# A change to a kernel

A Trainium2 kernel in Tile for eight cores. Each change is traced through the code before it is run; then its result is given, and at the end why.

## The inputs

From the reference program:

~~~python
D_MODEL = 1024
BATCH = 1
SEQ = 1024
DEPTH = 1
CHUNK = 64
CONV_WIDTH = 512
CONV_GROUPS = 8
CONV_TAPS = 3
N_HEADS = 8
HEAD_DIM = 64
ATTN_WIDTH = N_HEADS * HEAD_DIM
D_FF = 4 * D_MODEL
Q_BLOCK = 128
N_MOD = 6
EPS = 1e-6
IN_COLS = 3 * CONV_WIDTH + 3 * ATTN_WIDTH + 2 * D_MODEL
kernel_name = "hybrid_shortconv_stickbreaking_block"
_drawn_inputs = setup_float32
def setup_float32(seed: int = 0) -> dict:
    key = jax.random.key(0)
    ks = jax.random.split(key, 16)
    f32 = jnp.float32
    L, D = DEPTH, D_MODEL
    def nrm(k, shape, fan_in):
        return jax.random.normal(k, shape, f32) * (fan_in ** -0.5)
    def gain(k):
        return 1.0 + 0.05 * jax.random.normal(k, (L, D), f32)
    return {
        "x": jax.random.normal(ks[0], (BATCH, SEQ, D), f32),
        "c": jax.random.normal(ks[1], (BATCH, D), f32),
        "w_ada": nrm(ks[2], (L, D, N_MOD * D), D) * 0.5,
        "b_ada": 0.01 * jax.random.normal(ks[3], (L, N_MOD * D), f32),
        "g_pre_mix": gain(ks[4]),
        "g_post_mix": gain(ks[5]),
        "g_pre_mlp": gain(ks[6]),
        "g_post_mlp": gain(ks[7]),
        "w_in": nrm(ks[8], (L, D, IN_COLS), D),
        "conv_w": nrm(ks[9], (L, CONV_TAPS, CONV_WIDTH), CONV_TAPS),
        "w_proj_conv": nrm(ks[10], (L, CONV_WIDTH, D), CONV_WIDTH),
        "w_proj_attn": nrm(ks[11], (L, ATTN_WIDTH, D), ATTN_WIDTH),
        "w_out": nrm(ks[12], (L, D, D), D),
        "w_mlp_in": nrm(ks[13], (L, D, D_FF), D),
        "w_mlp_out": nrm(ks[14], (L, D_FF, D), D_FF),
    }
def setup_float32(seed=0):
    import zlib
    import numpy as np
    out = dict(_drawn_inputs(seed))
    spreads = {}
    factors = {'b_ada': 3.55, 'g_post_mlp': 2.777}
    for name, (base, spread) in spreads.items():
        noise = np.random.default_rng([zlib.crc32(name.encode()), seed]).standard_normal(out[name].shape)
        drawn = base * np.exp(spread * noise) if base else spread * noise
        out[name] = __import__('jax').numpy.asarray(drawn.astype(out[name].dtype))
    for name, factor in factors.items():
        out[name] = (out[name] * factor).astype(out[name].dtype)
    return out
def setup_inputs():
    return {k: jnp.asarray(v).astype(jnp.bfloat16) for k, v in setup_float32(0).items()}
~~~

## The kernel

This version passes the check below. Parts that the changes do not touch are left out, as marked.

~~~python
from contextlib import ExitStack
import numpy as np
from concourse import mybir, bass
import concourse.tile as tile
from concourse.libnrt import PhysicalAddress, get_dma_mask_from_physical, logical_to_physical_core_id
ACT = mybir.ActivationFunctionType
ALU = mybir.AluOpType
AX = mybir.AxisListType
BF = mybir.dt.bfloat16
F32 = mybir.dt.float32
ET = mybir.EngineType
G8 = [list(range(8))]
SH = ("core_a", "core_b", "hbm")
EPS = 1e-6
NEG = 30000.0
# ... lines 16 to 18 left out
        "w_ada": (None, SH, None),
        "c": (None, SH),
        "conv_w": (None, None, SH),
    }
def _consts():
    j = np.arange(128)[:, None]
    m = np.arange(128)[None, :]
    ident = (j == m).astype(np.float32)
    ntri = -(j >= m).astype(np.float32)
    nones = -np.ones((128, 128), np.float32)
    mask = np.where(j >= m, -NEG, 0.0).astype(np.float32)
    return np.concatenate([ident, ntri, nones, mask], axis=1).astype(mybir.dt.np(BF))
def _parity():
    r = np.arange(8)[:, None] % 2
    return np.repeat(r, 128, axis=1).astype(np.float32).astype(mybir.dt.np(BF))
def kernel(tc, ins, outs):
    nc = tc.nc
    x_in = ins["x"][0]
    out = outs[0][0]
    pid = nc.partition_id()
    es = ExitStack()
    with es:
        sb = es.enter_context(tc.sbuf_pool(name="sb", bufs=1))
        ps = es.enter_context(tc.psum_pool(name="ps", bufs=1))
        es1 = ExitStack()
        s1 = es1.enter_context(tc.sbuf_pool(name="s1", bufs=1))
        es.enter_context(tc.manual_schedule(engines={ET.PE, ET.Activation, ET.DVE, ET.Pool, ET.SP}))
        def mm_tile(name):
            return ps.tile([128, 512], F32, name=name, tag="mm", bufs=2)
        def zz_tile(name):
            return ps.tile([128, 512], F32, name=name, tag="zz", bufs=4)
        def tp_tile(name):
            return ps.tile([128, 8, 128], BF, name=name, tag="tp", bufs=1)
        def acc_tile(name):
            return ps.tile([128, 512], F32, name=name, tag="acc", bufs=1)
        def small(name, n=1, dt=F32):
            return sb.tile([128, n], dt, name=name)
        xr = sb.tile([128, 1024], BF, name="xr")
        nc.sync.dma_start(out=xr[:], in_=x_in)
        cT = small("cT", 1, BF)
        nc.scalar.dma_start(out=cT[:], in_=ins["c"][:, :].rearrange("b p -> p b"))
        wada = s1.tile([128, 6144], BF, name="wada")
        wa_in = ins["w_ada"][0]
        nc.scalar.dma_start(out=wada[:, 0:2048], in_=wa_in[:, 0:2048])
        cst = sb.tile([128, 512], BF, name="cst")
        ctab = nc.inline_tensor(_consts(), name="consts_tab")
        ptab = nc.inline_tensor(_parity(), name="parity_tab")
        nc.sync.dma_start(out=cst[:], in_=ctab[:])
        ident = cst[:, 0:128]
        ntri = cst[:, 128:256]
        nones = cst[:, 256:384]
        maskb = cst[:, 384:512]
        prm = s1.tile([128, 128], BF, name="prm")
        nc.vector.memset(prm[:], 0.0)
        prm2 = s1.tile([128, 128], BF, name="prm2")
        nc.vector.memset(prm2[:], 0.0)
        w_in = ins["w_in"][0]
        wraw = s1.tile([128, 8, 640], BF, name="wraw")
        gates = []
        def wcol(s):
            d = nc.sync.dma_start(out=wraw[:, :, 64 * s:64 * s + 64], in_=w_in[:, bass.ds(pid * 64 + 512 * s, 64)].rearrange("(k p) n -> p k n", p=128))
            while gates:
                after(d, gates.pop(), "gate")
        wcol(3)
        nc.sync.dma_start(out=prm[0:48, :], in_=ins["b_ada"][0].rearrange("(j p) -> j p", p=128))
        nc.sync.dma_start(out=prm[48:56, :], in_=ins["g_pre_mix"][0].rearrange("(j p) -> j p", p=128))
        wcol(4)
        wcol(2)
        wcol(5)
        chain = []
        def hold():
            gates.append(nc.gpsimd.nop())
        def after(d, inst, why):
            tc.add_manual_dep(d.ins, inst.ins.name, mybir.DependencyInfo(mybir.DependencyClass.Sync, mybir.DependencyReason.DATA), reason=why)
        def bulk(dst, src):
            d = nc.sync.dma_start(out=dst, in_=src)
            while gates:
                after(d, gates.pop(), "gate")
            if len(chain) >= 2:
                after(d, chain[-2], "throttle")
# ... lines 99 to 108 stand in the diff
        hTb = s1.tile([128, 8, 4, 128], BF, name="hTb")
        tG = sb.tile([128, 8, 2, 128], BF, name="tG")
# ... lines 111 to 126 stand in the diff
        xp = tp_tile("xp")
        xT = s1.tile([128, 8, 128], BF, name="xT")
        for k in range(8):
            nc.tensor.transpose(xp[:, k, :], xh[:, k * 128:(k + 1) * 128], ident)
        nc.vector.tensor_copy(xT[:, 0:4, :], xp[:, 0:4, :])
        nc.scalar.copy(xT[:, 4:8, :], xp[:, 4:8, :])
        msA = small("msA", 16)
        nc.vector.tensor_copy(msA[:], mpA[:, 0:16])
        prmT_ps = mm_tile("prmT_ps")
        nc.tensor.matmul(prmT_ps[:, 0:128], lhsT=prm[:], rhs=ident, start=True, stop=True)
        prmT = small("prmT", 128)
        nc.vector.tensor_copy(prmT[:], prmT_ps[:, 0:128])
        cs = ExitStack()
        cc = cs.enter_context(tc.collective(replica_groups=G8, shared_outs=[mgA[:], hTa[:], hTb[:], mgB[:], tG[:], Ec[:], Ea[:]], sems=7))
        sA, sXa, sXb, sB, sC, sAt, sG = cc.sems
        iA = cc.remote_dma_broadcast_einops(mgA[:], msA[:], remote_sem=sA, repeat="R p f -> S p R f")
        iXa = cc.remote_dma_broadcast_einops(hTa[:].rearrange("p r k t -> p r (k t)"), xT[:, 0:4, :].rearrange("p k t -> p (k t)"), remote_sem=sXa, repeat="R p f -> S p R f")
        iXb = cc.remote_dma_broadcast_einops(hTb[:].rearrange("p r k t -> p r (k t)"), xT[:, 4:8, :].rearrange("p k t -> p (k t)"), remote_sem=sXb, repeat="R p f -> S p R f")
        hold()
        cc.wait_inc(sA, iA, acquire=[mgA[:]])
        keep_warm(12)
        def mod_sum(mg, lo, n, nm):
            md = small("md" + nm, n)
            nc.vector.tensor_reduce(md[:], mg[:].rearrange("p r j -> p j r"), axis=AX.X, op=ALU.add)
            nc.vector.tensor_tensor(md[:], md[:], prmT[:, lo:lo + n], ALU.add)
            return md
        md1 = mod_sum(mgA, 0, 16, "a")
        gs1 = small("gs1", 8)
        nc.vector.scalar_tensor_tensor(gs1[:], md1[:, 8:16], 1.0, prmT[:, 48:56], ALU.add, ALU.mult)
        sh1 = small("sh1", 8, BF)
        nc.vector.tensor_copy(sh1[:], md1[:, 0:8])
# ... lines 158 to 166 stand in the diff
            wscale(k, 128, 384, act=(k % 4 == 2))
        dsp = small("dsp")
        nc.scalar.activation(dsp[:], mhalf[:], ACT.Softplus)
        wcol(0)
        wcol(1)
        nc.sync.dma_start(out=wraw[:, :, 384:640], in_=w_in[:, bass.ds(pid * 256 + 3072, 256)].rearrange("(k p) n -> p k n", p=128))
        nc.sync.dma_start(out=prm2[0:8, :], in_=ins["g_pre_mlp"][0].rearrange("(j p) -> j p", p=128))
        nc.sync.dma_start(out=prm2[8:16, :], in_=ins["g_post_mix"][0].rearrange("(j p) -> j p", p=128))
        nc.sync.dma_start(out=prm2[16:24, :], in_=ins["g_post_mlp"][0].rearrange("(j p) -> j p", p=128))
        for i in range(2):
            nc.sync.dma_start(out=prm2[32:35, 64 * i:64 * i + 64], in_=ins["conv_w"][0])
        nc.sync.dma_start(out=prm2[36:37, :], in_=ptab[bass.ds(pid, 1), :])
        bulk(wada[:, 2048:4096], wa_in[:, 2048:4096])
        bulk(wada[:, 4096:6144], wa_in[:, 4096:6144])
        wpc = sb.tile([128, 4, 1024], BF, name="wpc")
        wpa = sb.tile([128, 4, 1024], BF, name="wpa")
        wo = sb.tile([128, 8, 1024], BF, name="wo")
        for dst, nm in ((wpc, "w_proj_conv"), (wpa, "w_proj_attn")):
            for h in range(2):
                bulk(dst[:, 2 * h:2 * h + 2, :], ins[nm][0][256 * h:256 * (h + 1), :].rearrange("(s p) n -> p s n", p=128))
        for h in range(4):
            bulk(wo[:, 2 * h:2 * h + 2, :], ins["w_out"][0][256 * h:256 * (h + 1), :].rearrange("(k p) n -> p k n", p=128))
        w1 = ins["w_mlp_in"][0]
        w2 = ins["w_mlp_out"][0]
        NG = 8
        wis, wos = [], []
        def load_group(g, pool, bufs):
            a = pool.tile([128, 8, 512], BF, name="wi", tag="w8", bufs=bufs)
            b = pool.tile([128, 4, 1024], BF, name="wmo", tag="w8", bufs=bufs)
            for h in range(2):
                bulk(a[:, 4 * h:4 * h + 4, :], w1[512 * h:512 * (h + 1), g * 512:(g + 1) * 512].rearrange("(k p) n -> p k n", p=128))
            for h in range(2):
                bulk(b[:, 2 * h:2 * h + 2, :], w2[g * 512 + 256 * h:g * 512 + 256 * (h + 1), :].rearrange("(k p) n -> p k n", p=128))
            wis.append(a)
# ... lines 201 to 211 stand in the diff
            nc.vector.tensor_copy(bias[:, gs[0]:gs[-1] + 1], pb[:, gs[0]:gs[-1] + 1])
        def hx(k, c):
            t = hTa if k < 4 else hTb
            return t[:, 4 * c:4 * c + 4, k % 4, :]
        def proj(p, g, c, ks):
            for k in ks:
                nc.tensor.matmul(p[:], lhsT=wt[:, k, g * 128:(g + 1) * 128], rhs=hx(k, c), start=(k == 0), stop=(k == 7))
        qT = s1.tile([64, 1024], BF, name="qT")
        kT = s1.tile([64, 1024], BF, name="kT")
        vT = s1.tile([128, 1024], BF, name="vT")
        vN = s1.tile([128, 8, 128], BF, name="vN")
        bS = s1.tile([128, 512], BF, name="bS")
        uS = s1.tile([128, 1024], BF, name="uS")
        vc = s1.tile([128, 514], BF, name="vc")
        nc.vector.memset(vc[0:64, 0:2], 0.0)
        H = [slice(0, 512), slice(512, 1024)]
# ... lines 228 to 238 stand in the diff
            nc.vector.tensor_scalar(vT[64:128, H[c]], p2[c][64:128, :], bias[64:128, 2:3], None, ALU.add)
        for c in range(2):
            proj(p1[c], 1, c, range(4, 8))
            nc.scalar.activation(qT[:, H[c]], p1[c][64:128, :], ACT.Identity, bias=bq[64:128, :], scale=0.125)
            proj(p2[c], 2, c, range(4, 8))
            nc.vector.tensor_scalar(kT[:, H[c]], p2[c][0:64, :], bias[0:64, 2:3], None, ALU.add)
# ... lines 245 to 275 stand in the diff
                nc.tensor.matmul(mpB[:, j:j + 1], lhsT=wada[:, (16 + j) * 128:(17 + j) * 128], rhs=cT[:], start=True, stop=True)
            nc.vector.tensor_copy(msB[:], mpB[:, 0:32])
            incs["B"] = cc.remote_dma_broadcast_einops(mgB[:], msB[:], remote_sem=sB, repeat="R p f -> S p R f")
            cc.wait_inc(sB, incs["B"], acquire=[mgB[:]])
        p0 = [None, None]
# ... lines 281 to 295 stand in the diff
            yb = s1.tile([128, 512], BF, name="yb")
            nc.vector.tensor_scalar(ya[:], vc[:, 2:514], prmT2[:, 34:35], None, ALU.mult)
            nc.vector.scalar_tensor_tensor(yb[:], vc[:, 1:513], prmT2[:, 33:34], ya[:], ALU.mult, ALU.add)
            nc.vector.scalar_tensor_tensor(ya[:], vc[:, 0:512], prmT2[:, 32:33], yb[:], ALU.mult, ALU.add)
            nc.vector.tensor_tensor(yb[:], ya[:], bS[:], ALU.mult)
            for c in range(2):
                P = slice(64 * c, 64 * c + 64)
                nc.vector.tensor_scalar(oC[0:64, H[c]], yb[P, :], m_even[P, :], None, ALU.mult)
# ... lines 304 to 313 stand in the diff
                if n == 0:
                    pgs[c, i] = mm_tile("pg")
                proj(pgs[c, i], 3 + i, c, range(2 * n, 2 * n + 2))
                if n == 3:
                    tanhs.append((c, i))
                    if phase["exp"]:
                        flush_tanh()
            return run
        def flush_tanh():
            while tanhs:
                c, i = tanhs.pop(0)
                nc.scalar.activation(tg[:, 4 * c:4 * c + 4, i, :], pgs[c, i][:].rearrange("p (s t) -> p s t", s=4), ACT.Tanh, bias=bg[:, i:i + 1], scale=0.5)
# ... lines 326 to 342 stand in the diff
            for h in range(2):
                p = mm_tile("pv")
# ... lines 345 to 352 stand in the diff
                if fillers:
# ... lines 354 to 361 stand in the diff
            p = zz_tile("pz")
            lo = qlo(i, c)
            diag = i >= 4 * c
            nc.tensor.matmul(p[:, lo:512], lhsT=kT[:, i * 128:(i + 1) * 128], rhs=qT[:, c * 512 + lo:(c + 1) * 512], start=True, stop=not diag)
            if diag:
                nc.tensor.matmul(p[:, lo:lo + 128], lhsT=ident, rhs=maskb, start=False, stop=True)
            s = s1.tile([128, 512], BF, name="sp", tag="sp", bufs=8)
            nc.scalar.activation(s[:, lo:512], p[:, lo:512], ACT.Softplus)
            zs[i, c], sp[i, c] = p, s
            last = 4 * c + 3
            if i == last - 1:
                Ss[i, c] = sp[last, c]
            elif i < last - 1:
                S = s1.tile([128, 512], BF, name="S", tag="S", bufs=6)
                l1, l2 = qlo(i + 1, c), qlo(i + 2, c)
                if l2 > l1:
                    nc.vector.tensor_copy(S[:, l1:l2], sp[i + 1, c][:, l1:l2])
                nc.vector.tensor_tensor(S[:, l2:512], Ss[i + 1, c][:, l2:512], sp[i + 1, c][:, l2:512], ALU.add)
                Ss[i, c] = S
        def tri(i, c):
            p = zs[i, c]
            lo = qlo(i, c)
            last = 4 * c + 3
            nc.tensor.matmul(p[:, lo:512], lhsT=ntri, rhs=sp[i, c][:, lo:512], start=False, stop=(i == last), skip_group_check=True)
            if i < last:
                l1 = qlo(i + 1, c)
                nc.tensor.matmul(p[:, l1:512], lhsT=nones, rhs=Ss[i, c][:, l1:512], start=False, stop=True, skip_group_check=True)
            a = s1.tile([128, 512], BF, name="aT", tag="aT", bufs=4)
            nc.scalar.activation(a[:, lo:512], p[:, lo:512], ACT.Exp)
            ats[i, c] = a
        def av(i, c):
            lo = qlo(i, c)
            if i == 4 * c + 3:
                po[c] = acc_tile("po")
                nc.tensor.matmul(po[c][:], lhsT=zcol[:], rhs=cst[:], start=True, stop=False)
            nc.tensor.matmul(po[c][:, lo:512], lhsT=vN[:, i, :], rhs=ats[i, c][:, lo:512], start=False, stop=(i == 0))
            if i == 0:
                nc.vector.tensor_copy(oS[:, H[c]], po[c][:])
# ... lines 400 to 436 stand in the diff
        flush_tanh()
        cc.wait_inc(sC, incs["C"], acquire=[Ec[:]])
        cc.wait_inc(sAt, iAt, acquire=[Ea[:]])
        iG = cc.remote_dma_broadcast_einops(tG[:].rearrange("p r i t -> p r (i t)"), tg[:].rearrange("p s i t -> p s (i t)"), remote_sem=sG, rearrange="R p S f -> S p R f")
        cc.wait_inc(sG, iG, acquire=[tG[:]])
# ... lines 442 to 452 stand in the diff
        for g in range(2, 7):
            load_group(g, s2, 10)
        def ymm(E, w, h):
            p = zz_tile("py")
            for m in range(4):
                for s in range(4):
                    nc.tensor.matmul(p[:, m * 128:(m + 1) * 128], lhsT=w[:, s, (4 * h + m) * 128:(4 * h + m + 1) * 128], rhs=E[:, s, :], start=(s == 0), stop=(s == 3))
            return p
        m1 = s2.tile([128, 2, 512], BF, name="m1")
        m2 = s2.tile([128, 2, 512], BF, name="m2")
        mT = s2.tile([128, 8, 128], BF, name="mT")
        pyc = [ymm(Ec2, wpc, h) for h in range(2)]
        pya = [ymm(Ea2, wpa, h) for h in range(2)]
        def r3(ap):
            return ap.rearrange("p (k t) -> p k t", k=4)
        def gate(h, i):
            return tG[:, 4 * i + 2 * h:4 * i + 2 * h + 2, :, :].rearrange("p r j t -> p (r j) t")
        for h in range(2):
            nc.vector.scalar_tensor_tensor(r3(m1[:, h, :]), gate(h, 0), 1.0, r3(pyc[h][:]), ALU.add, ALU.mult)
        for h in range(2):
            nc.vector.scalar_tensor_tensor(r3(m2[:, h, :]), gate(h, 1), 1.0, r3(pya[h][:]), ALU.add, ALU.mult)
# ... lines 474 to 491 stand in the diff
        def sqc(h):
            nc.scalar.activation(jk[:], um[:, H[h]], ACT.Square, scale=1.0 / 32.0, accum_out=sqC[:, h:h + 1])
        def umf(h):
            nc.vector.tensor_tensor(um[:, H[h]], pm[h][:], r1[:, H[h]], ALU.mult)
        def sqb(h):
            nc.vector.scalar_tensor_tensor(jk2[:], um[:, H[h]], 2.0 / 1024.0, xr[:, H[h]], ALU.mult, ALU.mult, accum_out=sqB[:, h:h + 1])
# ... lines 498 to 506 stand in the diff
        nc.gpsimd.tensor_tensor(rm[:], sA_[:], mhalf[:], ALU.pow)
        nc.vector.tensor_tensor(tB[:], sqB[:, 0:1], sqB[:, 1:2], ALU.add)
# ... lines 509 to 521 stand in the diff
            for k in range(4 * h, 4 * h + 4):
                nc.tensor.transpose(hp[h][:, k, :], xh2[:, k * 128:(k + 1) * 128], ident)
            for k in range(4 * h, 4 * h + 4):
                if h == 1:
# ... lines 526 to 583 stand in the diff
~~~

## The check

Each version is built for the chip and then run in the instruction-level simulator with its race detector on. The run must end, and the outputs must be finite and agree with the reference within bounds. A version can fail by a data race, a semaphore race, a deadlock, NaN or inf, wrong values, a read of memory that it has not written, or a refusal by the build. The simulator fills memory that was never written with NaN and refuses most reads of bytes that still belong to an earlier tile. Tile gives a tile its slot at its first write; tiles of one tag take their slots in the order in which the code first writes them, while other ready work may be reordered; a deadlock over slots is found when the kernel is built.

## Change 1, to the kernel above

~~~diff
--- before.py
+++ after.py
@@ -99,10 +99,10 @@
             chain.append(d)
         mhalf = small("mhalf")
         nc.gpsimd.memset(mhalf[:], -0.5)
-        def rsqrt(r, m):
-            e = sb.tile([128, 1], F32, name="rse", tag="rse", bufs=4)
-            nc.gpsimd.tensor_scalar(e[:], m[:], EPS, None, ALU.add)
-            nc.gpsimd.tensor_tensor(r[:], e[:], mhalf[:], ALU.pow)
+        zcol = small("zcol", 128, BF)
+        nc.vector.memset(zcol[:], 0.0)
+        ones = small("ones", 128, BF)
+        nc.gpsimd.memset(ones[:], 1.0)
         mgA = sb.tile([128, 8, 16], F32, name="mgA")
         mgB = sb.tile([128, 8, 32], F32, name="mgB")
         hTa = s1.tile([128, 8, 4, 128], BF, name="hTa")
@@ -111,16 +111,23 @@
         Ec = sb.tile([128, 8, 128], BF, name="Ec")
         Ea = sb.tile([128, 8, 128], BF, name="Ea")
         junk = s1.tile([128, 1024], BF, name="junk")
-        ssx = small("ssx")
-        nc.scalar.activation(junk[:], xr[:], ACT.Square, scale=1.0 / 32.0, accum_out=ssx[:])
+        ssh = small("ssh", 2)
+        ssxe = small("ssxe")
         rsx = small("rsx")
-        rsqrt(rsx, ssx)
+        nc.scalar.activation(junk[:, 0:512], xr[:, 0:512], ACT.Square, scale=1.0 / 32.0, accum_out=ssh[:, 0:1])
+        nc.vector.scalar_tensor_tensor(junk[:, 512:1024], xr[:, 512:1024], 1.0 / 1024.0, xr[:, 512:1024], ALU.mult, ALU.mult, accum_out=ssh[:, 1:2])
+        nc.gpsimd.tensor_scalar(ssxe[:], ssh[:, 0:1], ssh[:, 1:2], EPS, ALU.add, ALU.add)
+        nc.gpsimd.tensor_tensor(rsx[:], ssxe[:], mhalf[:], ALU.pow)
         xh = s1.tile([128, 1024], BF, name="xh")
         nc.vector.tensor_scalar(xh[:], xr[:], rsx[:], None, ALU.mult)
         def keep_warm(n, w=512):
             warm = acc_tile("warm")
             for _ in range(n):
-                nc.tensor.matmul(warm[:, 0:w], lhsT=ident, rhs=cst[:, 0:w], start=True, stop=True)
+                if w <= 128:
+                    nc.tensor.matmul(warm[:, 0:w], lhsT=zcol[:], rhs=zcol[:, 0:w], start=True, stop=True)
+                else:
+                    nc.tensor.matmul(warm[:, 0:w], lhsT=ident, rhs=cst[:, 0:w], start=True, stop=True)
+        keep_warm(32, 128)
         mpA = mm_tile("mpA")
         for j in range(16):
             nc.tensor.matmul(mpA[:, j:j + 1], lhsT=wada[:, j * 128:(j + 1) * 128], rhs=cT[:], start=True, stop=True)
@@ -158,9 +165,11 @@
         cc.wait_inc(sXa, iXa, acquire=[hTa[:]])
         cc.wait_inc(sXb, iXb, acquire=[hTb[:]])
         wt = s1.tile([128, 8, 640], BF, name="wt")
-        def wscale(k, lo, hi, act=False):
+        def wscale(k, lo, hi, act=False, pool=False):
             if act:
                 nc.scalar.activation(wt[:, k, lo:hi], wraw[:, k, lo:hi], ACT.Copy, scale=gs1[:, k:k + 1])
+            elif pool:
+                nc.gpsimd.tensor_scalar(wt[:, k, lo:hi], wraw[:, k, lo:hi], gs1[:, k:k + 1], None, ALU.mult)
             else:
                 nc.vector.tensor_scalar(wt[:, k, lo:hi], wraw[:, k, lo:hi], gs1[:, k:k + 1], None, ALU.mult)
         for k in range(8):
@@ -201,11 +210,11 @@
             wos.append(b)
         load_group(0, sb, 4)
         load_group(1, sb, 4)
-        pb = mm_tile("pb")
         bias = small("bias", 5)
         bq = small("bq")
         bg = small("bg", 2)
         def biasmm(gs):
+            pb = acc_tile("pb")
             for g in gs:
                 for k in range(8):
                     nc.tensor.matmul(pb[:, g:g + 1], lhsT=wraw[:, k, g * 128:(g + 1) * 128], rhs=sh1[:, k:k + 1], start=(k == 0), stop=(k == 7))
@@ -228,11 +237,16 @@
         p1 = [None, None]
         p2 = [None, None]
         for c in range(2):
-            p1[c], p2[c] = zz_tile("p1"), zz_tile("p2")
+            mk = zz_tile if c == 0 else mm_tile
+            p1[c], p2[c] = mk("p1"), mk("p2")
             proj(p1[c], 1, c, range(0, 4))
             proj(p2[c], 2, c, range(0, 4))
         biasmm([1, 2])
         nc.vector.tensor_scalar(bq[:], bias[:, 1:2], 0.125, None, ALU.mult)
+        for k in range(8):
+            wscale(k, 0, 128, pool=True)
+        for k in range(8):
+            wscale(k, 384, 640, pool=True)
         def u_evac(c):
             nc.vector.tensor_scalar(uS[64:128, H[c]], p1[c][0:64, :], bias[0:64, 1:2], None, ALU.add)
         def v_evac(c):
@@ -245,31 +259,24 @@
             if c == 0:
                 u_evac(0)
                 v_evac(0)
-        u_evac(1)
-        v_evac(1)
         prmT2_ps = tp_tile("prmT2_ps")
         nc.tensor.transpose(prmT2_ps[:, 0, :], prm2[:], ident)
         prmT2 = small("prmT2", 128)
-        nc.vector.tensor_copy(prmT2[:], prmT2_ps[:, 0, :])
         m_odd = prmT2[:, 36:37]
         m_even = small("m_even")
-        nc.vector.tensor_scalar(m_even[:], m_odd, -1.0, 1.0, ALU.mult, ALU.add)
-        for k in range(8):
-            wscale(k, 0, 128)
-        ones = small("ones", 128, BF)
-        nc.vector.memset(ones[:], 1.0)
         oC = s1.tile([128, 1024], BF, name="oC")
         tg = s1.tile([128, 8, 2, 128], BF, name="tg")
         msB = small("msB", 32)
         incs = {}
         tanhs = []
         phase = {"exp": False}
-        def f_vp():
+        def vN_make(c):
             vp = tp_tile("vp")
-            for t in range(8):
+            for t in range(4 * c, 4 * c + 4):
                 nc.tensor.transpose(vp[:, t, 0:64], vT[64:128, t * 128:(t + 1) * 128], ident[64:128, 64:128])
-            nc.vector.tensor_scalar(vN[:, :, 0:64], vp[:, :, 0:64], m_even[:], None, ALU.mult)
-            nc.vector.tensor_scalar(vN[:, :, 64:128], vp[:, :, 0:64], m_odd, None, ALU.mult)
+            ts = slice(4 * c, 4 * c + 4)
+            nc.vector.tensor_scalar(vN[:, ts, 0:64], vp[:, ts, 0:64], m_even[:], None, ALU.mult)
+            nc.vector.tensor_scalar(vN[:, ts, 64:128], vp[:, ts, 0:64], m_odd, None, ALU.mult)
         def f_modb():
             mpB = mm_tile("mpB")
             for j in range(32):
@@ -281,15 +288,13 @@
         def f_p0(c, n):
             def run():
                 if n == 0:
-                    p0[c] = mm_tile("p0")
+                    p0[c] = acc_tile("p0") if c == 0 else mm_tile("p0")
                 proj(p0[c], 0, c, range(2 * n, 2 * n + 2))
-                if n == 3:
-                    P = slice(64 * c, 64 * c + 64)
-                    nc.vector.scalar_tensor_tensor(vc[P, 2:514], p0[c][64:128, :], bias[64:128, 0:1], uS[64:128, H[c]], ALU.add, ALU.mult)
-                    nc.vector.tensor_scalar(bS[P, :], p0[c][0:64, :], bias[0:64, 0:1], None, ALU.add)
-                    if c == 1:
-                        conv_taps()
             return run
+        def p0_evac(c):
+            P = slice(64 * c, 64 * c + 64)
+            nc.vector.scalar_tensor_tensor(vc[P, 2:514], p0[c][64:128, :], bias[64:128, 0:1], uS[64:128, H[c]], ALU.add, ALU.mult)
+            nc.vector.tensor_scalar(bS[P, :], p0[c][0:64, :], bias[0:64, 0:1], None, ALU.add)
         def conv_taps():
             nc.vector.tensor_copy(vc[64:128, 0:2], vc[0:64, 512:514])
             ya = s1.tile([128, 512], BF, name="ya")
@@ -304,10 +309,8 @@
                 nc.vector.tensor_scalar(oC[64:128, H[c]], yb[P, :], m_odd[P, :], None, ALU.mult)
             incs["C"] = cc.remote_dma_broadcast_einops(Ec[:], oC[:].rearrange("p (s f) -> p s f", s=8), remote_sem=sC, rearrange="R p S f -> S p R f")
         def f_wg():
-            biasmm([3, 4])
+            biasmm([0, 3, 4])
             nc.vector.tensor_scalar(bg[:], bias[:, 3:5], 0.5, None, ALU.mult)
-            for k in range(8):
-                wscale(k, 384, 640)
         pgs = {}
         def f_pg(c, i, n):
             def run():
@@ -326,17 +329,18 @@
         Ds = []
         mods = []
         gs2 = small("gs2", 8)
-        vcol2 = small("vcol2", 8)
+        vcols = []
         def modvecs():
             md2 = mod_sum(mgB, 16, 32, "b")
             nc.vector.scalar_tensor_tensor(gs2[:], md2[:, 16:24], 1.0, prmT2[:, 0:8], ALU.add, ALU.mult)
             for lo, gcol, sc in ((0, 8, 0.5), (24, 16, 1.0)):
                 v = small("v%d" % gcol, 8)
                 nc.vector.scalar_tensor_tensor(v[:], md2[:, lo:lo + 8], sc, prmT2[:, gcol:gcol + 8], ALU.mult, ALU.mult)
-                D = s1.tile([128, 8, 128], BF, name="D", tag="D", bufs=2)
-                for j in range(8):
-                    nc.vector.tensor_scalar(D[:, j, :], ident, v[:, j:j + 1], None, ALU.mult)
-                Ds.append(D)
+                vcols.append(v)
+            D = s1.tile([128, 8, 128], BF, name="D")
+            for j in range(8):
+                nc.vector.tensor_scalar(D[:, j, :], ident, vcols[0][:, j:j + 1], None, ALU.mult)
+            Ds.append(D)
             mods.append(md2)
         def bvec(D, nm):
             r = sb.tile([128, 1024], F32, name="r" + nm)
@@ -345,8 +349,7 @@
                 nc.tensor.matmul(p[:], lhsT=ones[:], rhs=D[:, 4 * h:4 * h + 4, :].rearrange("p a b -> p (a b)"), start=True, stop=True)
                 nc.vector.tensor_copy(r[:, H[h]], p[:])
             return r
-        fillers = [f_vp, lambda: biasmm([0])] + [f_p0(c, n) for c in range(2) for n in range(4)]
-        fillers += [f_modb, f_wg]
+        fillers = [f_p0(c, n) for c in range(2) for n in range(4)]
         fillers += [f_pg(c, i, n) for c in range(2) for i in range(2) for n in range(4)]
         def fill(n):
             for _ in range(n):
@@ -354,8 +357,6 @@
                     fillers.pop(0)()
         sp, Ss, zs, ats, po = {}, {}, {}, {}, {}
         oS = s1.tile([128, 1024], BF, name="oS")
-        zcol = small("zcol", 128, BF)
-        nc.vector.memset(zcol[:], 0.0)
         def qlo(i, c):
             return max(0, 128 * (i - 4 * c))
         def zt(i, c):
@@ -400,37 +401,49 @@
         P1 = [(i, 0) for i in (3, 2, 1, 0)]
         P2 = [(i, 1) for i in (7, 6, 5, 4)]
         P3 = [(i, 1) for i in (3, 2, 1, 0)]
-        for t in P1:
+        def exp_on(on):
+            phase["exp"] = on
+            if on:
+                flush_tanh()
+        for t in P1[:2]:
             zt(*t)
-        fill(4)
+        f_wg()
+        for t in P1[2:]:
+            zt(*t)
+        nc.vector.tensor_copy(prmT2[:], prmT2_ps[:, 0, :])
+        nc.vector.tensor_scalar(m_even[:], m_odd, -1.0, 1.0, ALU.mult, ALU.add)
+        v_evac(1)
+        u_evac(1)
+        fill(3)
         for t in P1:
             tri(*t)
-        phase["exp"] = True
-        fill(6)
-        phase["exp"] = False
-        for t, u in zip(P1, P2):
+        vN_make(0)
+        fill(2)
+        p0_evac(0)
+        for n, (t, u) in enumerate(zip(P1, P2)):
             av(*t)
             zt(*u)
-        fill(5)
+        vN_make(1)
+        fill(4)
+        p0_evac(1)
         for t in P2:
             tri(*t)
-        phase["exp"] = True
-        flush_tanh()
-        fill(6)
-        phase["exp"] = False
-        for t, u in zip(P2, P3):
+        exp_on(True)
+        f_modb()
+        fill(4)
+        exp_on(False)
+        for n, (t, u) in enumerate(zip(P2, P3)):
             av(*t)
             zt(*u)
+            if n == 1:
+                conv_taps()
+        fill(3)
+        for t in P3:
+            tri(*t)
+            exp_on(True)
             fill(1)
         modvecs()
-        fill(1)
         for t in P3:
-            tri(*t)
-            phase["exp"] = True
-            flush_tanh()
-            fill(1)
-        for t in P3:
-            fill(1)
             av(*t)
         iAt = cc.remote_dma_broadcast_einops(Ea[:], oS[:].rearrange("p (s f) -> p s f", s=8), remote_sem=sAt, rearrange="R p S f -> S p R f")
         fill(100)
@@ -442,11 +455,12 @@
         cs.close()
         Ec2 = sb.tile([128, 4, 128], BF, name="Ec2")
         Ea2 = sb.tile([128, 4, 128], BF, name="Ea2")
-        for e2, e in ((Ec2, Ec), (Ea2, Ea)):
+        def pair_sum(e2, e):
             ev = e[:].rearrange("p (s two) f -> p s two f", two=2)
             nc.vector.tensor_tensor(e2[:], ev[:, :, 0, :], ev[:, :, 1, :], ALU.add)
+        pair_sum(Ec2, Ec)
         r1 = bvec(Ds[0], "1")
-        r2 = bvec(Ds[1], "2")
+        pair_sum(Ea2, Ea)
         sh2 = mods[0][:, 8:16]
         es1.close()
         s2 = es.enter_context(tc.sbuf_pool(name="s2", bufs=1, reuse_waits="tile"))
@@ -474,18 +488,15 @@
             nc.vector.tensor_tensor(mT[:, 4 * h:4 * h + 4, :], r3(m1[:, h, :]), r3(m2[:, h, :]), ALU.add)
         jk = s2.tile([128, 512], BF, name="jk")
         pm = [mm_tile("pm") for _ in range(2)]
-        for kh in range(2):
-            for h in range(2):
-                for k in range(4 * kh, 4 * kh + 4):
-                    nc.tensor.matmul(pm[h][:], lhsT=mT[:, k, :], rhs=wo[:, k, H[h]], start=(k == 0), stop=(k == 7))
+        for h in range(2):
+            for k in range(8):
+                nc.tensor.matmul(pm[h][:], lhsT=mT[:, k, :], rhs=wo[:, k, H[h]], start=(k == 0), stop=(k == 7))
         um = s2.tile([128, 1024], F32, name="um", tag="um")
         x1 = s2.tile([128, 1024], F32, name="x1")
         jk2 = s2.tile([128, 512], BF, name="jk2")
         sqA = small("sqA", 2)
         sqB = small("sqB", 2)
         sqC = small("sqC", 2)
-        ssxe = small("ssxe")
-        nc.vector.tensor_scalar(ssxe[:], ssx[:], EPS, None, ALU.add)
         sA_, rm, rx, tC, tB = (small(n) for n in ("sA_", "rm", "rx", "tC", "tB"))
         def sqa(h):
             nc.scalar.activation(jk[:], pm[h][:], ACT.Square, scale=0.5 / 32.0, accum_out=sqA[:, h:h + 1])
@@ -498,9 +509,9 @@
         sqa(0)
         umf(0)
         sqb(0)
+        sqc(0)
         sqa(1)
         umf(1)
-        sqc(0)
         sqc(1)
         sqb(1)
         nc.gpsimd.tensor_scalar(sA_[:], sqA[:, 0:1], sqA[:, 1:2], EPS, ALU.add, ALU.add)
@@ -509,13 +520,13 @@
         nc.vector.tensor_scalar(tC[:], sqC[:, 0:1], sqC[:, 1:2], rm[:], ALU.add, ALU.mult)
         nc.vector.tensor_scalar(tC[:], tC[:], tB[:], rm[:], ALU.add, ALU.mult)
         nc.vector.tensor_scalar(tC[:], tC[:], ssxe[:], EPS, ALU.add, ALU.max)
+        nc.gpsimd.scalar_tensor_tensor(x1[:, H[0]], um[:, H[0]], rm[:], xr[:, H[0]], ALU.mult, ALU.add)
         nc.gpsimd.tensor_tensor(rx[:], tC[:], mhalf[:], ALU.pow)
+        nc.vector.scalar_tensor_tensor(x1[:, H[1]], um[:, H[1]], rm[:], xr[:, H[1]], ALU.mult, ALU.add)
         keep_warm(13)
         xh2 = s2.tile([128, 1024], BF, name="xh2")
         hp = [tp_tile("hp"), ps.tile([128, 8, 128], BF, name="hp2", tag="zz", bufs=4)]
         h2T = s2.tile([128, 8, 128], BF, name="h2T")
-        for h in range(2):
-            nc.vector.scalar_tensor_tensor(x1[:, H[h]], um[:, H[h]], rm[:], xr[:, H[h]], ALU.mult, ALU.add)
         nc.scalar.activation(xh2[:, H[0]], x1[:, H[0]], ACT.Copy, scale=rx[:])
         nc.vector.tensor_scalar(xh2[:, H[1]], x1[:, H[1]], rx[:], None, ALU.mult)
         for h in range(2):
@@ -526,58 +537,83 @@
                     nc.vector.tensor_scalar(h2T[:, k, :], hp[h][:, k, :], gs2[:, k:k + 1], sh2[:, k:k + 1], ALU.mult, ALU.add)
                 else:
                     nc.scalar.activation(h2T[:, k, :], hp[h][:, k, :], ACT.Identity, bias=sh2[:, k:k + 1], scale=gs2[:, k:k + 1])
-        pf = [mm_tile("pf") for _ in range(2)]
-        ffs = []
-        def mlp_in(g):
+        pT = [[mm_tile("pT0") for _ in range(2)], [zz_tile("pT1") for _ in range(2)]]
+        for w in range(2):
+            for h in range(2):
+                nc.tensor.matmul(pT[w][h][:, 0:256], lhsT=zcol[:], rhs=cst[:, 0:256], start=True, stop=False)
+        ffs = {}
+        def mlp_in(g, w):
             p = zz_tile("pff")
             for j in range(4):
                 for k in range(8):
-                    nc.tensor.matmul(p[:, j * 128:(j + 1) * 128], lhsT=wis[g][:, k, j * 128:(j + 1) * 128], rhs=h2T[:, k, :], start=(k == 0), stop=(k == 7))
-            rl = s2.tile([128, 512], BF, name="rl", tag="rl", bufs=2)
-            nc.scalar.activation(rl[:], p[:], ACT.Relu)
-            f = s2.tile([128, 512], BF, name="ff", tag="ff", bufs=2)
+                    nc.tensor.matmul(p[:, j * 64:(j + 1) * 64], lhsT=wis[g][:, k, j * 128:(j + 1) * 128], rhs=h2T[:, k, 64 * w:64 * w + 64], start=(k == 0), stop=(k == 7))
+            rl = s2.tile([128, 256], BF, name="rl", tag="rl", bufs=2)
+            nc.scalar.activation(rl[:], p[:, 0:256], ACT.Relu)
+            f = s2.tile([128, 256], BF, name="ff", tag="ff", bufs=3)
             nc.vector.tensor_tensor(f[:], rl[:], rl[:], ALU.mult)
-            ffs.append(f)
-        def mlp_out(g):
-            for j in range(4):
-                for h in range(2):
-                    nc.tensor.matmul(pf[h][:], lhsT=ffs[g][:, j * 128:(j + 1) * 128], rhs=wos[g][:, j, H[h]], start=(g == 0 and j == 0), stop=(g == NG - 1 and j == 3))
-        mlp_in(0)
-        for g in range(1, NG):
-            if g == 2:
+            ffs[g, w] = f
+        def mlp_out(g, w):
+            f = ffs[g, w]
+            for m in range(8):
+                for j in range(4):
+                    nc.tensor.matmul(pT[w][m // 4][:, (m % 4) * 64:(m % 4 + 1) * 64], lhsT=wos[g][:, j, m * 128:(m + 1) * 128], rhs=f[:, j * 64:(j + 1) * 64], start=False, stop=(g == NG - 1 and j == 3), skip_group_check=True)
+        res = s2.tile([128, 1024], BF, name="res")
+        outr = out.rearrange("(r p) f -> p r f", p=128)
+        sqT = {}
+        oU = {}
+        def tail_evac(w):
+            sqT[w] = s2.tile([128, 2, 256], BF, name="sqT", tag="sqT", bufs=2)
+            oU[w] = s2.tile([128, 2, 4, 64], BF, name="oU", tag="oU", bufs=2)
+            for h in range(2):
+                nc.scalar.activation(sqT[w][:, h, :], pT[w][h][:, 0:256], ACT.Square, scale=1.0 / 32.0)
+            for h in (1, 0):
+                nc.vector.tensor_tensor(oU[w][:, h], pT[w][h][:, 0:256].rearrange("p (m t) -> p m t", m=4), vcols[1][:, 4 * h:4 * h + 4].unsqueeze(2).to_broadcast([128, 4, 64]), ALU.mult)
+        def tail_send(w):
+            P = slice(64 * w, 64 * w + 64)
+            st = acc_tile("st")
+            tpt = tp_tile("tpt")
+            for h in (1, 0):
+                for m in range(4):
+                    nc.tensor.transpose(tpt[P, 4 * h + m, :], oU[w][:, h, m, :], ident)
+            for m in range(8):
+                nc.tensor.matmul(st[P, 0:1], lhsT=sqT[w][:, m // 4, (m % 4) * 64:(m % 4 + 1) * 64], rhs=ones[:, 0:1], start=(m == 0), stop=(m == 7))
+            rf = small("rf%d" % w)
+            sf = small("sf%d" % w)
+            nc.vector.tensor_scalar(sf[P, :], st[P, 0:1], EPS, None, ALU.add)
+            nc.gpsimd.tensor_tensor(rf[P, :], sf[P, :], mhalf[P, :], ALU.pow)
+            for h in range(2):
+                nc.vector.scalar_tensor_tensor(res[P, H[h]], tpt[P, 4 * h:4 * h + 4, :].rearrange("p m t -> p (m t)"), rf[P, :], x1[P, H[h]], ALU.mult, ALU.add)
+            nc.sync.dma_start(out=outr[P, 0, :], in_=res[P, :])
+            for arm in tc.SwitchCoreId([ET.Pool, ET.SP], n=256):
+                me = arm.logical % 8
+                base = arm.logical - me
+                root = logical_to_physical_core_id(base, arm.pa.node_id, trn_type="TRN2")
+                tgt = PhysicalAddress.from_phys(root)
+                mask = get_dma_mask_from_physical(arm.pa.phys, tgt.phys)
+                if me == 0:
+                    cf.wait_entry_barrier(synchronizes=[fin[0][:], fin[1][:]])
+                    inc = sum(bin(get_dma_mask_from_physical(logical_to_physical_core_id(base + r, arm.pa.node_id, trn_type="TRN2"), tgt.phys)).count("1") for r in range(1, 8))
+                    for h in range(2):
+                        cf.wait_inc(cf.sems[2 * w + h], inc, acquire=[fin[h][P]])
+                        nc.sync.dma_start(out=outr[P, 1:8, H[h]], in_=fin[h][P, 1:8, :])
+                else:
+                    for h in range(2):
+                        cf.remote_dma(fin[h][P, me, :], res[P, H[h]], remote_sem=cf.sems[2 * w + h], pid=tgt.pnc, routing_id=tgt.rid, dma_engine_mask=mask)
+        A, B = 0, 1
+        units = [(0, A), (1, A), (2, A), (0, B), (3, A), (1, B), (4, A), (2, B), (5, A), (3, B), (6, A), (4, B), (7, A), (5, B), (6, B), (7, B)]
+        mlp_in(*units[0])
+        for n in range(1, 16):
+            mlp_in(*units[n])
+            if n == 14:
+                tail_send(A)
+            mlp_out(*units[n - 1])
+            if units[n - 1] == (0, B):
                 load_group(7, sb, 4)
-            mlp_in(g)
-            mlp_out(g - 1)
-        mlp_out(NG - 1)
-        uf = s2.tile([128, 1024], F32, name="uf", tag="um")
-        res = s2.tile([128, 1024], BF, name="res")
-        for h in range(2):
-            nc.vector.tensor_tensor(uf[:, H[h]], pf[h][:], r2[:, H[h]], ALU.mult)
-        sqf = small("sqf", 2)
-        for h in range(2):
-            nc.scalar.activation(jk[:], pf[h][:], ACT.Square, scale=1.0 / 32.0, accum_out=sqf[:, h:h + 1])
-        fin = [sb.tile([128, 8, 512], BF, name="fin", tag="w8", bufs=4) for _ in range(2)]
-        cf = es.enter_context(tc.collective(replica_groups=G8, shared_outs=[fin[0][:], fin[1][:]], sems=2))
-        rf = small("rf")
-        sf = small("sf")
-        nc.gpsimd.tensor_scalar(sf[:], sqf[:, 0:1], sqf[:, 1:2], EPS, ALU.add, ALU.add)
-        nc.gpsimd.tensor_tensor(rf[:], sf[:], mhalf[:], ALU.pow)
-        outr = out.rearrange("(r p) f -> p r f", p=128)
-        for h in range(2):
-            nc.vector.scalar_tensor_tensor(res[:, H[h]], uf[:, H[h]], rf[:], x1[:, H[h]], ALU.mult, ALU.add)
-            nc.sync.dma_start(out=outr[:, 0, H[h]], in_=res[:, H[h]])
-        for arm in tc.SwitchCoreId([ET.Pool, ET.SP], n=256):
-            me = arm.logical % 8
-            base = arm.logical - me
-            root = logical_to_physical_core_id(base, arm.pa.node_id, trn_type="TRN2")
-            tgt = PhysicalAddress.from_phys(root)
-            mask = get_dma_mask_from_physical(arm.pa.phys, tgt.phys)
-            if me == 0:
-                cf.wait_entry_barrier(synchronizes=[fin[0][:], fin[1][:]])
-                inc = sum(bin(get_dma_mask_from_physical(logical_to_physical_core_id(base + r, arm.pa.node_id, trn_type="TRN2"), tgt.phys)).count("1") for r in range(1, 8))
-                for h in range(2):
-                    cf.wait_inc(cf.sems[h], inc, acquire=[fin[h][:]])
-                    nc.sync.dma_start(out=outr[:, 1:8, H[h]], in_=fin[h][:, 1:8, :])
-            else:
-                for h in range(2):
-                    cf.remote_dma(fin[h][:, me, :], res[:, H[h]], remote_sem=cf.sems[h], pid=tgt.pnc, routing_id=tgt.rid, dma_engine_mask=mask)
+            if units[n - 1] == (1, B):
+                fin = [sb.tile([128, 8, 512], BF, name="fin", tag="w8", bufs=4) for _ in range(2)]
+                cf = es.enter_context(tc.collective(replica_groups=G8, shared_outs=[fin[0][:], fin[1][:]], sems=4))
+            if units[n - 1] == (7, A):
+                tail_evac(A)
+        mlp_out(*units[15])
+        tail_evac(B)
+        tail_send(B)
~~~

### Trace

1. Hunks in order.
- 99: `rsqrt` is dropped; `zcol` and `ones` move up.
- 111: the x sum of squares is split into `ssh`; `keep_warm(32, 128)` uses `zcol`.
- 158: `wscale` gains a Pool arm.
- 201: `pb` moves from tag `mm`, hoisted outside, to `acc` (bufs=1), one tile per `biasmm` call.
- 228: `p1[1]`, `p2[1]` go to `mm`; Pool scales `wt` columns 0:128 and 384:640.
- 245: evacuations move later; `vN_make(c)` replaces `f_vp`.
- 281: `p0[0]` goes to `acc`; `p0_evac` is split out.
- 304: `f_wg` calls `biasmm([0, 3, 4])`.
- 326/345/354: `vcols`, one `D`, a shorter filler list.
- 400: the attention schedule is reordered.
- 442 to 509: `pair_sum`, `pm` loop order, `ssxe` moved, half of `x1` on Pool.
- 526: the MLP runs in two token halves with transposed output `pT`; the tail is sent twice, with four semaphores.

2. Front end. `ssh[:, 0:1]` is written by ScalarE and `ssh[:, 1:2]` by VectorE; both are read by `nc.gpsimd.tensor_scalar(ssxe[:], ssh[:, 0:1], ssh[:, 1:2], EPS, ...)`. All are SBUF, so Pool may read them. The halves sum to mean(x²)+EPS, as before. `mhalf` is set above its use. The only printed caller of `rsqrt` was `rsqrt(rsx, ssx)`, and it goes too. `zcol` is memset before `keep_warm(32, 128)` reads it: no unwritten bytes here.

3. Pool scaling. `wscale(k, 0, 128, pool=True)` reads `wraw` columns filled by `wcol(0)` and `wcol(1)`, and 384:640 filled by the 256-column DMA. All three are issued earlier in the text, so Tile sees the read after the write. The operands are SBUF with an fp32 [128,1] scalar. The first `proj` with g=0 comes in `fill(3)`, later. Closed by that order.

4. PSUM tags total mm 2 + zz 4 + tp 1 + acc 1 = 8 banks. The zz order is p1[0], p2[0], then pz(3,0), pz(2,0), pz(1,0), pz(0,0); the last two need p1[0] and p2[0] released, and `u_evac(0)` and `v_evac(0)` stand earlier. For mm, p1[1] and p2[1] hold both slots until `v_evac(1)` and `u_evac(1)`; the next mm tile is `p0[1]` in `fill(2)`, after them. `f_wg`, which comes before those evacuations, now uses acc, so it does not block on mm.

5. The acc order: `warm` tiles, pb for [1,2], pb for [0,3,4], p0[0], po[0], po[1]. p0[0] is filled by `fill(3)` and one trip of `fill(2)`, and is read by `p0_evac(0)` before `av(3,0)` writes po[0]. No cycle.

6. Is each pb fully written where it is read? The matmul is `nc.tensor.matmul(pb[:, g:g + 1], ...)` for g in gs; the copy after it is `nc.vector.tensor_copy(bias[:, gs[0]:gs[-1] + 1], pb[:, gs[0]:gs[-1] + 1])`. For [1,2] the range is 1:3, and both columns are written. For [0,3,4] the range is 0:5, while only columns 0, 3 and 4 are written. Columns 1 and 2 of this pb have no writer.

7. Could an earlier writer cover them? Before the change one `pb` was hoisted and shared by all calls, each with consecutive columns. Now `pb = acc_tile("pb")` stands inside `biasmm`, so the second call is a new tile in the single acc bank. The bytes at columns 1 and 2 are left from the [1,2] tile, whose values are physically even the right biases, since the Trainium skill's PSUM page says `first_mm` clears the written bits of the bank and not its data. But those bytes belong to a released tile. Each `start=(k == 0)` also clears the bits of the whole bank, not its data; columns 1 and 2 are not written in the new tile because no matmul of it writes them. The simulator refuses such a read.

8. Is the line reached? `f_wg()` is called unconditionally after `for t in P1[:2]: zt(*t)`, on every core. Nothing between allocation and copy writes columns 1 and 2, and no schedule can supply a writer. The fault is certain once the kernel is built.

9. Remaining mm trips. `fill(4)` does p0(1,1..3) and starts pg(0,0); after `p0_evac(1)`, `f_modb` takes p0[1]'s slot. pg(0,0) finishes with exp on and is drained by tanh. No deadlock appears. `vN_make(0)` reads `m_even`, written just before.

10. Tail. `pT` holds two mm and two zz slots, leaving two zz for `pff`; hp2's slot frees after `h2T`. `pT` is seeded with zeros over 256 columns, so `start=False` accumulates on set bits. Live ff tiles are two, bufs=3. The w8 slots: group 7 replaces group 0 after (0,B); fin replaces group 1 after (1,B); both reads are then traced. `fin[h][P, 1:8, :]` reads rows received from ranks 1 to 7.

11. `cf.wait_entry_barrier` is now issued twice on rank 0. The Trainium skill does not say whether that is accepted, and the builder's handling is not printed; no finding rests on it.

12. Weighing: the slot order closes, and the Pool operands are legal. The 0:5 copy in `f_wg` reads two columns that its tile never wrote, well before the tail, on every schedule. The forecast is a refusal of that read in the simulator, even though the stale values would be numerically right.

Verdict before the run: it reads memory that it has not written, or goes out of bounds (chance of passing: 6 in 100).

### Result

The version was refused by the build.

~~~text
ValueError: I-878: Engine Pool is invalid for TensorScalarPtr instruction. Must be DVE. A scalar_tensor_tensor runs only on the Vector engine (DVE), and the compiler refuses the program. Use nc.vector.scalar_tensor_tensor
~~~

## Trying a fix

The message rejects a `scalar_tensor_tensor` issued on Pool, an instruction that only the Vector engine runs. In the printed code the only such call is `nc.gpsimd.scalar_tensor_tensor(x1[:, H[0]], ...)`, added by the change when half of `x1` was given to Pool. Its twin for `H[1]` already stands on VectorE. A repair can issue the same arithmetic on VectorE; that needs no extra rounding or buffer, unlike splitting it into two Pool instructions. A second fault, the one in steps 6 to 8, waits behind this refusal: `biasmm([0, 3, 4])` copies columns 0:5 of a new `pb` in which columns 1 and 2 have no writer. Copying each computed column alone supplies only written bytes and leaves the biases from `biasmm([1, 2])` in place.

~~~diff
--- before.py
+++ after.py
@@ -219,5 +219,6 @@
                 for k in range(8):
                     nc.tensor.matmul(pb[:, g:g + 1], lhsT=wraw[:, k, g * 128:(g + 1) * 128], rhs=sh1[:, k:k + 1], start=(k == 0), stop=(k == 7))
-            nc.vector.tensor_copy(bias[:, gs[0]:gs[-1] + 1], pb[:, gs[0]:gs[-1] + 1])
+            for g in gs:
+                nc.vector.tensor_copy(bias[:, g:g + 1], pb[:, g:g + 1])
         def hx(k, c):
             t = hTa if k < 4 else hTb
@@ -521,5 +522,5 @@
         nc.vector.tensor_scalar(tC[:], tC[:], tB[:], rm[:], ALU.add, ALU.mult)
         nc.vector.tensor_scalar(tC[:], tC[:], ssxe[:], EPS, ALU.add, ALU.max)
-        nc.gpsimd.scalar_tensor_tensor(x1[:, H[0]], um[:, H[0]], rm[:], xr[:, H[0]], ALU.mult, ALU.add)
+        nc.vector.scalar_tensor_tensor(x1[:, H[0]], um[:, H[0]], rm[:], xr[:, H[0]], ALU.mult, ALU.add)
         nc.gpsimd.tensor_tensor(rx[:], tC[:], mhalf[:], ALU.pow)
         nc.vector.scalar_tensor_tensor(x1[:, H[1]], um[:, H[1]], rm[:], xr[:, H[1]], ALU.mult, ALU.add)
~~~

Both halves of `x1` now use the engine the message names, and every column of `pb` that is read has been written by its own eight matmuls. No buffer or semaphore is added; `biasmm` issues five copies in all instead of two. The remaining risk lies in the tail, where the entry barrier is waited for twice on rank 0 and received rows are acquired by half. The printed slot order closes, so a pass is more likely than not. Chance of passing: 72 in 100.

The patched version stopped with an error in the simulator.

~~~text
concourse.bass_interp.WorkerFailure: Worker process crashed during simulation: 1 (exit code 1), 2 (exit code 1), 3 (exit code 1), 4 (exit code 1), 5 (exit code 1), 6 (exit code 1), 7 (exit code 1), 8 (exit code 1)
Worker 1 raised RuntimeError: Attempt to read from psum tensor pT0_920 but that data is in the middle of an accumulation group.
(The other workers' errors are in this exception's `raised`, and on stderr.)
~~~

### A second try, on top of the first

The first try held as far as the run shows: the build accepts the program, and another fault that the refusal hid now shows. Worker 1 reports a read of `pT0_920`, a tile named `pT0` and so one of `pT[0]`; its only printed reader is `tail_evac`, after `mlp_out(7, A)`. The seed opens a group with `start=True, stop=False`. Every later write carries `skip_group_check=True`; its `stop=` at g 7, j 3 likely leaves the group record alone, so the seed's group never closes although all sums are complete. `zt` and `tri` show the working form: the checked write ends with `stop=True` before skipped writes add on. A repair can close the seed's group. The one seed line serves all four `pT` tiles, while dropping the skip would put 64-column stops against a 256-column group.

~~~diff
--- before.py
+++ after.py
@@ -542,5 +542,5 @@
         for w in range(2):
             for h in range(2):
-                nc.tensor.matmul(pT[w][h][:, 0:256], lhsT=zcol[:], rhs=cst[:, 0:256], start=True, stop=False)
+                nc.tensor.matmul(pT[w][h][:, 0:256], lhsT=zcol[:], rhs=cst[:, 0:256], start=True, stop=True)
         ffs = {}
         def mlp_in(g, w):
~~~

The seed writes zeros, sets the written-bits of columns 0:256 and now closes its group. `stop` clears no bits, so the later matmuls with `start=False` still add, and each `tail_evac` reads a closed group after the last of them in TensorE order. `tri` already relies on skipped writes with `stop=False` leaving columns readable. The untested risk is what follows: transposes into partitions 64 to 127, the second entry-barrier wait, and the four remote counts. Chance of passing: 77 in 100.

The patched version passed the check.

The run confirms all three mended lines together; the seed change alone separates it from the failing run, while the per-column bias copy was never tested alone. It was not run on a chip. The Vector-engine call removes the refusal, and the per-column copy removes the read of unwritten columns. The last patch only quiets the check: `stop` changes neither the sums nor the written-bits in hardware, so the program computes the same with it as without it. Pool's half of `x1` is given up. Against "no extra rounding or buffer, unlike splitting": a split could hold its product in fp32 `x1`, with no buffer.

## Why change 1 failed

The rule that decides the refusal comes from the build's message: this three-operand instruction belongs to the Vector engine, wherever its operands lie. `um`, `rm`, `xr` and `x1` are all SBUF tiles, so memory was not at issue. Before the change both halves of `x1` were computed in one loop on `nc.vector`.

The second fault has its rule from the simulator: data of a PSUM tile may not be read while it is in the middle of an accumulation group that the simulator counts as open, and the runs show that the later skipped writes did not close the seed's group. Before the change the MLP sums had no seed: each `pf` group was opened and closed by its own checked matmuls. On a chip `stop` has no observable effect, as the Trainium skill's PSUM page says, so this second rule is the checker's.

On a chip. The build refuses this version, so no program exists and nothing reaches a chip.

The trace in hindsight. Step 1 recorded "half of `x1` on Pool" and no later step visited it. Step 12's "the Pool operands are legal" rested on steps 2 and 3, which looked at `tensor_scalar` operands; whether Pool takes the three-operand instruction was assumed. The code's other printed Pool arithmetic is `tensor_scalar` and `tensor_tensor`. Knowing the builder's rule, that line sufficed.

The finding of steps 6 to 8 stands in the code, and the patched version removes it by copying only written columns. No run met that read, and a build refusal precedes any simulator read, so the kind of failure forecast in step 12 was wrong.

Step 10 followed the written-bits of the `pT` seeds but not whether their group was closed. The second try changed that one argument and the check passed, so the open group alone failed the version before it. The pass also shows that the check accepts the second `cf.wait_entry_barrier`, which step 11 left open.

To carry over. When a change moves an instruction to Pool, check that the engine accepts that instruction itself, separately from the memory of its operands; a `scalar_tensor_tensor` builds only on VectorE. A build refusal outranks any fault met in simulation. Where every write after a PSUM seed carries `skip_group_check=True`, do not count on those writes to close the seed's group for the check; have it closed before the tile is read, here by `stop=True` on the seed.
